# A change to a kernel

A Trainium2 kernel in raw Bass. Each change is traced through the code before it is run; then its result is given, and at the end why.

## The inputs

From the reference program:

~~~python
D_MODEL = 1024
BATCH = 1
SEQ = 256
DEPTH = 1
DEC_BATCH = 8
DEC_SEQ = 1
PAST_LEN = 2048
PAGE_SIZE = 128
N_META = 16
CONV_WIDTH = 31
D_CONV = D_MODEL
N_RET_HEADS = 4
RET_DK = D_MODEL // N_RET_HEADS
RET_DV = 2 * RET_DK
D_QK = N_RET_HEADS * RET_DK
D_V = N_RET_HEADS * RET_DV
CHUNK = 128
ROPE_BASE = 10000.0
N_GROUPS = 4
EXPERTS_PER_GROUP = 4
N_EXPERTS = N_GROUPS * EXPERTS_PER_GROUP
TOP_K_INNER = 2
D_EXPERT = D_MODEL // 2
EPS = 1e-6
D_IN = 2 * D_CONV + 2 * D_QK + 2 * D_V + 2 * D_MODEL
kernel_name = 'hybrid_conv_retention_hmoe_step'
_drawn_inputs = setup_inputs
def setup_inputs(seed: int = 0) -> dict:
    key = jax.random.key(seed)
    ks = jax.random.split(key, 32)
    def nrm(k, shape, scale):
        return jax.random.normal(k, shape, jnp.float32) * scale
    L = DEPTH
    return {
        'x_prompt': nrm(ks[0], (BATCH, SEQ, D_MODEL), 1.0),
        'x_sample': nrm(ks[1], (DEC_BATCH, DEC_SEQ, D_MODEL), 1.0),
        'state_ret': nrm(ks[2], (L, DEC_BATCH, N_RET_HEADS, RET_DK, RET_DV), 0.5),
        'state_conv': nrm(ks[3], (L, DEC_BATCH, CONV_WIDTH - 1, D_CONV), 0.5),
        'meta_tokens': nrm(ks[4], (N_META, D_MODEL), 1.0),
        'norm_mix_g': 1.0 + nrm(ks[5], (L, D_MODEL), 0.02),
        'w_in': nrm(ks[6], (L, D_MODEL, D_IN), D_MODEL ** -0.5),
        'b_gates': nrm(ks[7], (L, 2 * D_MODEL), 0.02),
        'conv_w': nrm(ks[8], (L, CONV_WIDTH, D_CONV), CONV_WIDTH ** -0.5),
        'conv_b': nrm(ks[9], (L, D_CONV), 0.02),
        'conv_ln_g': 1.0 + nrm(ks[10], (L, D_CONV), 0.02),
        'conv_ln_b': nrm(ks[11], (L, D_CONV), 0.02),
        'w_conv_out': nrm(ks[12], (L, D_CONV, D_MODEL), D_CONV ** -0.5),
        'ret_gn_g': 1.0 + nrm(ks[13], (L, D_V), 0.02),
        'w_ret_out': nrm(ks[14], (L, D_V, D_MODEL), D_V ** -0.5),
        'w_o': nrm(ks[15], (L, D_MODEL, D_MODEL), D_MODEL ** -0.5),
        'norm_ffn_g': 1.0 + nrm(ks[16], (L, D_MODEL), 0.02),
        'w_coarse': nrm(ks[17], (L, D_MODEL, N_GROUPS), D_MODEL ** -0.5),
        'b_coarse': nrm(ks[18], (L, N_GROUPS), 0.01),
        'w_fine': nrm(ks[19], (L, D_MODEL, N_EXPERTS), D_MODEL ** -0.5),
        'b_fine': nrm(ks[20], (L, N_EXPERTS), 0.01),
        'w_gate_e': nrm(ks[21], (L, N_EXPERTS, D_MODEL, D_EXPERT), D_MODEL ** -0.5),
        'w_up_e': nrm(ks[22], (L, N_EXPERTS, D_MODEL, D_EXPERT), D_MODEL ** -0.5),
        'w_down_e': nrm(ks[23], (L, N_EXPERTS, D_EXPERT, D_MODEL), D_EXPERT ** -0.5),
        'norm_final_g': 1.0 + nrm(ks[24], (D_MODEL,), 0.02),
    }
def setup_inputs(seed=0):
    import zlib
    import numpy as np
    out = dict(_drawn_inputs(seed))
    spreads = {}
    factors = {'b_gates': 8.0,
     'conv_ln_g': 19.187,
     'conv_ln_b': 18.75,
     'ret_gn_g': 21.54,
     'b_coarse': 22.365,
     'b_fine': 31.529,
     'norm_final_g': 7.822,
     'norm_ffn_g': 5.113}
    for name, (base, spread) in spreads.items():
        noise = np.random.default_rng([zlib.crc32(name.encode()), seed]).standard_normal(out[name].shape)
        drawn = base * np.exp(spread * noise) if base else spread * noise
        out[name] = __import__('jax').numpy.asarray(drawn.astype(out[name].dtype))
    for name, factor in factors.items():
        out[name] = (out[name] * factor).astype(out[name].dtype)
    return out
~~~

## The kernel

This version passes the check below. Parts that the changes do not touch are left out, as marked.

~~~python
import concourse.bass as bass
from concourse import mybir
from contextlib import ExitStack
import numpy as np
D = 1024
KT = D // 128
SEQ, NMETA, NSAMP = 256, 16, 8
TP = NMETA + SEQ
T = TP + NSAMP
TOKENS = [(0, 128), (128, 128), (256, T - 256)]
ARRIVAL = (0, 2, 1)
NH, DK, DV = 4, 256, 512
ET = NH * DV // 128
# ... lines 14 to 20 left out
CAP = 128
N = T - NMETA
MT = [(0, 128), (128, 128), (256, N - 256)]
OUT = slice(NMETA, T)
# ... lines 25 to 124 left out
FIRST = {}
# ... lines 126 to 145 left out
def laid_out_weights(A):
    cols = {"q": 2048, "k": 3072, "v": 4096, "glu_a": 0, "glu_b": 1024, "gret": 6144, "gate_a": 8192, "gate_b": 9216}
# ... lines 148 to 157 left out
        elif s in ("cout", "wo"):
            at = u[1] * 128
            piece = A["w_conv_out" if s == "cout" else "w_o"][0][:, at:at + 256]
        elif s in ("g", "u"):
# ... lines 162 to 180 left out
        elif s in ("q", "k", "v", "glu_b"):
            add((("m", w), "A"))
        elif s in ("glu_a", "cout", "wo"):
            add((("m", w), "D"))
        elif s in ("gate_b", "gate_a", "gret"):
# ... lines 186 to 257 left out
for _i, (_name, _f) in enumerate(TILES):
    _cnt[_f] += 1
    TILE[_name] = (_i, _f, _cnt[_f])
for _w, _u in enumerate(UNITS):
# ... lines 262 to 268 left out
def build(nc, A, W, L, H2, YD, C, C2, O):
# ... lines 270 to 272 left out
    with ctx:
# ... lines 274 to 282 left out
        xT = sb("xT", [128, KT, N])
# ... lines 284 to 286 left out
        sg = sb("sg", [128, 2, T])
        rstd = sb("rstd", [128, T])
# ... lines 289 to 298 left out
        with ExitStack() as mx:
            def mo(sets):
# ... lines 301 to 305 left out
                            out[n] = inner.enter_context(nc.sbuf_tensor(n, shape, dt))
                            size += -(-int(np.prod(shape[1:])) * 4 // 32) * 32
                    most = max(most, size)
                mx.enter_context(nc.sbuf_tensor(f"hold_{s[0][0]}", [128, most // 4], f32))
# ... lines 310 to 323 stand in the diff
            csamp = mx.enter_context(nc.sbuf_tensor("csamp", [128, KT, NSAMP], f32))
            R6 = mo([[("qk", [128, 2, 2, T], f32)], [("gsq", [128, 4, T], f32)]])
            R7 = mo([[("rot", [128, 2, 2, T], f32)], [("S_five", [128, 2, DV], f32)]])
            S_out = mx.enter_context(nc.sbuf_tensor("S_out", [128, 2, DV], f32))
            qm = mx.enter_context(nc.sbuf_tensor("qm", [128, KT, NSAMP, NSAMP], f32))
            utok = S_out
        with ExitStack() as me:
# ... lines 331 to 337 left out
            hs = KT * T * 4 * 2
# ... lines 339 to 344 left out
            x_hi, x_lo = mt("x_hi", [128, 2, KT, CAP], f32r), mt("x_lo", [128, 2, KT, CAP], f32r)
            ring_hi, ring_lo = [None] * ES, [None] * ES
            ring_hi[3], ring_lo[3] = mt("ring_hi3", [128, 2048], f32r), mt("ring_lo3", [128, 2048], f32r)
            room(early + [x_hi, x_lo, ring_hi[3], ring_lo[3]], hs + ET * T * 4 * 2)
# ... lines 349 to 358 left out
            pt = mt("pt", [128, 2, N], f32r)
# ... lines 360 to 367 left out
        for n, tt in enumerate((2, 0, 1)):
# ... lines 369 to 374 left out
        on_hi, on_lo, m_hi, m_lo = R1["on_hi"], R1["on_lo"], R1["m_hi"], R1["m_lo"]
        gb = R1["gb"]
        oT, stT, yb, ga = R2["oT"], R2["stT"], R2["yb"], R2["ga"]
        qT, kT, c_hi, c_lo = R3["qT"], R3["kT"], R3["c_hi"], R3["c_lo"]
        conv, S_ring, ln_sq = R4["conv"], R5["S_ring"], R5["ln_sq"]
# ... lines 380 to 408 left out
        hi_ready, lo_ready = sem("hi_ready"), sem("lo_ready")
# ... lines 410 to 415 left out
        y_ready, yhi_ready, ylo_ready = sem("y_ready"), sem("yhi_ready"), sem("ylo_ready")
        m_ready, mhi_ready, mlo_ready = sem("m_ready"), sem("mhi_ready"), sem("mlo_ready")
        cc_ready, csq_ready, cz_ready, chi_ready, clo_ready, csig_ready = (sem(n) for n in ("cc_ready", "csq_ready", "cz_ready", "chi_ready", "clo_ready", "csig_ready"))
# ... lines 419 to 496 left out
        def _(sp):
# ... lines 498 to 500 left out
            def load_weights(c):
                before = RAW_BEFORE[c]
                if before is None and c >= NCM:
                    sp.wait_ge(clo_ready, KT)
                elif before is not None:
                    if before < NCM:
                        sp.wait_ge(lo_ready, 2 * before + 2)
# ... lines 508 to 545 left out
        def _(pool):
# ... lines 547 to 586 left out
            pool.wait_ge(clo_ready, KT)
# ... lines 588 to 591 left out
            def clear_rows(rd):
# ... lines 593 to 596 left out
                pool.wait_ge(zeroed, 16 * -(-2 * N // CAP) * (rd + 1))
            clear_rows(0)
            pool.wait_ge(h2_out, 16 * 3)
            def gather(e, rd):
                pool.indirect_dma_start(xg[:, e % 2, :], None, H2, bass.IndirectOffsetOnAxis(ap=idx[:, e:e + 1], axis=0),
                                        bounds_check=N - 1, oob_is_err=False).then_inc(xg_in[e % 2], 16)
            def scatter(e, rd):
                evacuated(pool, ("dn", e, 1, rd))
                pool.indirect_dma_start(YD, bass.IndirectOffsetOnAxis(ap=idx[:, NE + e:NE + e + 1], axis=0), Y[:, e % 2, :], None,
                                        bounds_check=2 * N - 1, oob_is_err=False).then_inc(y_out[e % 2], 16)
# ... lines 607 to 626 left out
        def _(act):
# ... lines 628 to 632 left out
            def hi(w):
# ... lines 634 to 639 left out
                act.activation(part_view(w_hi, w), raw_view(w), ACT.Copy).then_inc(hi_ready, 1)
            def hi_chunk(k):
# ... lines 642 to 644 left out
                act.activation(ring_view(ring_hi, k), raw[raw_slot(c)][:, :].rearrange("p (k n) -> p k n", k=4),
                               ACT.Copy).then_inc(chunk_hi, 1)
            def squares(half):
                for tt, (t0, nt) in enumerate(MT):
# ... lines 649 to 658 left out
            def scaled(n):
                act.wait_ge(S_in[n % SLOTS], 16 * (n // SLOTS + 1))
                v = state(n)[:, :, :].rearrange("p t e -> p (t e)")
                act.activation(v, v, ACT.Copy, scale=GAMMA[n // 8]).then_inc(S_scaled, 1)
# ... lines 663 to 674 left out
            hi(0)
            act.wait_ge(vec_in, 16)
            for f in range(KT):
                seen(act, ("xt", f))
                act.activation(h_hi[:, f, :], bank(("xt", f))[:, 0:T], ACT.Copy,
                               scale=par[:, PAR["norm_mix"] + f:PAR["norm_mix"] + f + 1]).then_inc(hhi_ready, 1)
            hi(1)
            act.activation(pick[:, :], ident[0:80, 96:104], ACT.Copy).then_inc(pick_ready, 1)
            act.wait_ge(pick_ready, 1)
            act.activation(pick[0:24, :], ident[0:24, 16:24], ACT.Copy).then_inc(pick_ready, 1)
            act.activation(pick[32:56, :], ident[32:56, 48:56], ACT.Copy).then_inc(pick_ready, 1)
            for w in range(NMIX):
# ... lines 687 to 693 stand in the diff
                    for hf in range(2):
                        act.wait_ge(cdev_ready, hf + 1)
                        act.activation(ln_sq[:, 4 * hf:4 * hf + 4, OUT], conv[:, 4 * hf:4 * hf + 4, OUT], ACT.Square).then_inc(csq_ready, 1)
                for f in [f for f in range(ET) if ON_AT[f] == w]:
                    if f == 0:
                        seen(act, ("o", NH - 1, 3))
                        act.wait_ge(vlo_ready, NH)
                    if f == 7:
                        seen(act, ("S", NH - 1, 1))
# ... lines 703 to 713 stand in the diff
                        act.wait_ge(rot_ready, p - 1)
                    seen(act, ("m", w))
                    cols = OUT if s == "q" else slice(0, T)
                    free(act.activation(qk[:, p % 2, i % 2, cols], bank(("m", w))[:, cols], ACT.Copy,
                                        scale=1.0 if s == "q" else DK ** -0.5))
                if s == "v":
# ... lines 720 to 724 left out
                    free(act.activation(vT[:, i % 2, :], bank(("m", w))[:, 0:T], ACT.Copy))
                if s == "glu_b":
# ... lines 727 to 729 left out
                    free(act.activation(sg[:, i % 2, :], bank(("m", w))[:, 0:T], ACT.Sigmoid))
                if s == "gret":
# ... lines 732 to 736 left out
                if s == "ret" and i % 2 == 1:
                    seen(act, ("m", w))
                    if i == 1:
                        act.wait_ge(ylo_ready, ET)
                    free(act.activation(yb[:, i // 2, OUT], bank(("m", w))[:, OUT], ACT.Copy))
                if s == "gate_b":
# ... lines 743 to 745 left out
                if s == "gate_a":
# ... lines 747 to 749 left out
                if w == FIRST["q"]:
                    act.wait_ge(con_in, 16)
                if FIRST["v"] < w <= FIRST["v"] + 16:
                    j = w - 1 - FIRST["v"]
                    seen(act, ("vt", j))
                    b = bank(("vt", j))
                    act.activation(v_tok[j // 4][:, 0:2, j % 4 * 128:(j % 4 + 1) * 128], b[:, 0:256].rearrange("p (t n) -> p t n", t=2), ACT.Copy)
                    free(act.activation(v_tok[j // 4][0:24, 2, j % 4 * 128:(j % 4 + 1) * 128], b[0:24, 256:384], ACT.Copy))
                if STEP0 <= w < STEP0 + STEPS:
# ... lines 759 to 763 left out
                    if 4 <= k <= 16 and k % 4 == 0:
                        h = k // 4 - 1
                        for dt in range(2):
# ... lines 767 to 769 left out
                            free(act.activation(S_out[:, dt, :], bank(("S", h, dt))[:, :], ACT.Copy))
                    if k < 16 and k % 4 == 0:
# ... lines 772 to 784 left out
                        for q in (32, 0):
                            act.activation(P_two[q:q + 16, :], P[0:16, 416:432], ACT.Copy).then_inc(phi_ready, 1)
# ... lines 787 to 791 left out
                    if k >= 4 and k % 4 == 0 and k <= 16:
# ... lines 793 to 796 left out
                        for q in range(4):
                            ins = act.activation(osb[32 * q:32 * q + NSAMP, :], o_samp[32 * q:32 * q + NSAMP, :], ACT.Copy)
                        ins.then_inc(osb_ready, 1)
                    if k >= 5 and (k - 5) % 4 == 0 and k <= 17:
                        h = (k - 5) // 4
                        seen(act, ("ot", h))
                        free(act.activation(oT[:, 4 * h:4 * h + 4, TP:T],
                                            bank(("ot", h))[:, 0:32].rearrange("p (f n) -> p f n", f=4), ACT.Copy))
                    if k >= 6 and (k - 6) % 4 == 0 and k <= 18:
# ... lines 806 to 809 left out
                        act.activation(gsq[:, :, OUT], oT[:, 4 * h:4 * h + 4, OUT], ACT.Square).then_inc(osq_ready, 1)
# ... lines 811 to 816 left out
                    if k in (20, 21):
# ... lines 818 to 822 left out
                        free(act.activation(utok[0:PAD + NSAMP, q, :], bank(("ut", q))[0:PAD + NSAMP, :], ACT.Copy))
                if STEP0 - 1 <= w < STEP0 + 15 and (w - STEP0 + 1) % 4 == 0:
# ... lines 825 to 832 left out
                    act.activation(v_two[0:24, h % 2, :], v_tok[h][0:24, 2, :], ACT.Copy).then_inc(vhi_ready, 1)
                    act.activation(v_two[64:80, h % 2, :], v_tok[h][0:16, 2, :], ACT.Copy).then_inc(vhi_ready, 1)
# ... lines 835 to 839 left out
                if w == FIRST["cout"]:
# ... lines 841 to 844 left out
                if LN_SIG <= w < LN_SIG + 4:
                    act.wait_ge(cz_ready, 1)
                    for f in range(2 * (w - LN_SIG), 2 * (w - LN_SIG) + 2):
                        g = par[:, PAR["ln_g"] + f:PAR["ln_g"] + f + 1]
                        b = par[:, PAR["ln_b"] + f:PAR["ln_b"] + f + 1]
                        act.activation(ln_sq[:, f, OUT], conv[:, f, OUT], ACT.Silu, scale=g, bias=b).then_inc(csig_ready, 1)
# ... lines 851 to 857 stand in the diff
                if w == FIRST["wo"] + 5:
                    hi_chunk(1)
                if w == NMIX - 1:
                    hi_chunk(2)
            act.wait_ge(mcon_in, 16)
            act.activation(count_r[:, :], mcon[:, 0:256], ACT.Copy).then_inc(count_ready, 1)
# ... lines 864 to 873 left out
            for tt, (t0, nt) in enumerate(MT):
                act.wait_ge(h2_ready, 4 + tt)
                free(act.activation(xk[0:nt, tt, 512:1024], bank(("xk", 1, tt))[0:nt, :], ACT.Copy))
            def x_parts(e, rd):
                for hf in range(2):
                    seen(act, ("xp", e, hf, rd))
                    act.activation(x_hi[:, e % 2, 4 * hf:4 * hf + 4, :],
                                   bank(("xp", e, hf, rd))[:, :].rearrange("p (k c) -> p k c", k=4), ACT.Copy).then_inc(xhi_ready, 1)
            def experts_act(rd):
# ... lines 883 to 891 left out
                for e in range(NE + 1):
                    g = n_e + e
                    if e < NE:
# ... lines 895 to 899 left out
                        if e == 0:
                            evacuated(act, ("ws", rd))
# ... lines 902 to 904 left out
                    if e > 0:
# ... lines 906 to 908 left out
                        act.activation(aT_hi[:, :, :], bank(("tr", e - 1, rd))[:, :].rearrange("p (k c) -> p k c", k=4),
                                       ACT.Copy).then_inc(aThi_ready, 1)
# ... lines 911 to 943 left out
        def _(dve):
# ... lines 945 to 951 left out
            def lo(w):
# ... lines 953 to 955 left out
                dve.tensor_tensor(part_view(w_lo, w), raw_view(w), part_view(w_hi, w).bitcast(f32), ALU.subtract).then_inc(lo_ready, 1)
            def lo_chunk(k):
                dve.wait_ge(chunk_hi, k + 1)
                dve.tensor_tensor(ring_view(ring_lo, k), raw[raw_slot(NCM + k)][:, :].rearrange("p (k n) -> p k n", k=4),
                                  ring_view(ring_hi, k).bitcast(f32), ALU.subtract).then_inc(chunk_lo, 1)
# ... lines 961 to 970 left out
            def halved(src):
                n = KT
                while n > 1:
                    n //= 2
                    ins = dve.tensor_tensor(ln_sq[:, 0:n, OUT], src[:, 0:n, OUT], src[:, n:2 * n, OUT], ALU.add)
                    src = ln_sq
# ... lines 977 to 1007 left out
            for n_tt, tt in enumerate(ARRIVAL):
# ... lines 1009 to 1012 left out
            lo(0)
            dve.wait_ge(vec_in, 16)
            for f in range(KT):
                dve.wait_ge(hhi_ready, f + 1)
                free(dve.scalar_tensor_tensor(out=h_lo[:, f, :], in0=bank(("xt", f))[:, 0:T],
                                              scalar=par[:, PAR["norm_mix"] + f:PAR["norm_mix"] + f + 1],
                                              in1=h_hi[:, f, :].bitcast(f32), op0=ALU.mult, op1=ALU.subtract))
            lo(1)
            dve.tensor_tensor(wrg[:, :, :], wr, par[:, PAR["norm_ffn"]:PAR["norm_ffn"] + KT].rearrange("p (k a) -> p k a", a=1)
                              .broadcast_to([128, KT, 20]), ALU.mult).then_inc(wrg_ready, 1)
            cos2 = cst("cos").rearrange("p (a t) -> p a t", a=1).broadcast_to([128, 2, T])
            sin2 = cst("sin").rearrange("p (a t) -> p a t", a=1).broadcast_to([128, 2, T])
            for w in range(NMIX):
# ... lines 1026 to 1040 stand in the diff
                    evacuated(dve, ("m", w))
                    if p == 0:
                        dve.wait_ge(con_in, 16)
                    if p >= 1:
                        dve.wait_ge(rot_ready, p)
                    dve.tensor_tensor(rot[:, 0, :, cols], qk[:, p % 2, :, cols], cos2[:, :, cols], ALU.mult)
                    link(dve.tensor_tensor(rot[:, 1, :, cols], qk[:, p % 2, :, cols], sin2[:, :, cols], ALU.mult))
                    dve.tensor_tensor(dst[:, i - 1, cols], rot[:, 0, 0, cols], rot[:, 1, 1, cols], ALU.subtract)
                    dve.tensor_tensor(dst[:, i, cols], rot[:, 1, 0, cols], rot[:, 0, 1, cols], ALU.add).then_inc(rot_ready, 1)
                if s == "glu_a":
                    evacuated(dve, ("m", w - 2))
                    seen(dve, ("m", w))
                    free(dve.tensor_tensor(u[:, i, PAD:UW], bank(("m", w))[:, 0:T], sg[:, i % 2, :], ALU.mult))
                    n["u"] = 2 * (i // 2) - 1 if i % 2 == 0 else i
                if s == "gret":
                    evacuated(dve, ("m", w))
                    g = par[:, PAR["gn_g"] + i:PAR["gn_g"] + i + 1]
                    dve.scalar_tensor_tensor(out=oT[:, i, OUT], in0=oT[:, i, OUT], scalar=g, in1=sg[:, i % 2, OUT],
                                             op0=ALU.mult, op1=ALU.mult).then_inc(y_ready, 1)
                if s == "cout":
                    evacuated(dve, ("m", FIRST["gate_b"] + i))
                    dve.tensor_tensor(yb[:, i, OUT], yb[:, i, OUT], gb[:, i, OUT], ALU.mult).then_inc(gb_used, 1)
# ... lines 1063 to 1067 left out
                    dve.tensor_tensor(yb[:, i, OUT], yb[:, i, OUT], ga[:, i, OUT], ALU.add).then_inc(m_ready, 1)
                if s == "wo":
# ... lines 1070 to 1072 left out
                    free(dve.tensor_tensor(xT[:, i, :], bank(("m", w))[:, 0:N], xT[:, i, :], ALU.add))
# ... lines 1074 to 1103 left out
                if w == FIRST["v"]:
# ... lines 1105 to 1110 left out
                    for b in range(NSAMP):
                        last = dve.tensor_copy(qm[:, :, b, b:b + 1], qT[:, :, TP + b:TP + b + 1])
                    last.then_inc(qm_ready, 1)
                if STEP0 <= w < STEP0 + STEPS:
                    k = w - STEP0
                    if k < 16 and k % 4 == 0:
                        h = k // 4
                        dve.wait_ge(vhi_ready, 2 * h + 1)
                        dve.tensor_tensor(v_two[32:56, h % 2, :], v_tok[h][0:24, 2, :], v_two[0:24, h % 2, :].bitcast(f32),
                                          ALU.subtract).then_inc(vlo_ready, 1)
# ... lines 1121 to 1140 left out
                    if k < 16 and k % 4 == 0:
                        h = k // 4
                        dve.wait_ge(khi_ready, 2 * h + 2)
                        dve.scalar_tensor_tensor(out=k_two[64:80, :], in0=bank(("kt", h, 1))[0:16, 0:DK], scalar=kdecay[0:16, 2, h:h + 1],
                                                 in1=k_two[0:16, :].bitcast(f32), op0=ALU.mult, op1=ALU.subtract).then_inc(klo_ready, 1)
                        dve.wait_ge(phi_ready, 2 * h + 2)
                        dve.tensor_tensor(P_two[64:80, :], P[0:16, 416:432], P_two[0:16, :].bitcast(f32), ALU.subtract).then_inc(plo_ready, 1)
                    if k >= 6 and (k - 6) % 4 == 0 and k <= 18:
# ... lines 1149 to 1151 left out
                        mb = bank(("gm", h))[:, OUT].rearrange("p (a t) -> p a t", a=1).broadcast_to([128, 4, N])
                        v = oT[:, 4 * h:4 * h + 4, OUT]
                        free(dve.tensor_tensor(v, v, mb, ALU.subtract))
                    if k >= 7 and (k - 7) % 4 == 0 and k <= 19:
# ... lines 1156 to 1158 left out
                        rb = rstd[:, OUT].rearrange("p (a t) -> p a t", a=1).broadcast_to([128, 4, N])
                        v = oT[:, 4 * h:4 * h + 4, OUT]
# ... lines 1161 to 1164 left out
                if 0 < w - STEP0 <= KT:
                    f = w - STEP0 - 1
                    dve.scalar_tensor_tensor(out=conv[:, f, TP:T], in0=u[:, f, PAD + TP:UW], scalar=cw[:, f, CW - 1:CW],
# ... lines 1168 to 1174 left out
                if w == LN_MEAN:
                    seen(dve, ("lm",))
                    mb = bank(("lm",))[:, OUT].rearrange("p (a t) -> p a t", a=1).broadcast_to([128, 4, N])
                    for hf in range(2):
                        dve.tensor_tensor(conv[:, 4 * hf:4 * hf + 4, OUT], conv[:, 4 * hf:4 * hf + 4, OUT], mb, ALU.subtract).then_inc(cdev_ready, 1)
                    dve.wait_ge(cdev_ready, 2)
                    free(dve.nop())
                if w == LN_MEAN + 1:
                    dve.wait_ge(csq_ready, 2)
                    halved(ln_sq)
                if w == LN_VAR:
                    evacuated(dve, ("lv",))
                    link(dve.reciprocal(rstd[:, OUT], rstd[:, OUT]))
                    rb = rstd[:, OUT].rearrange("p (a t) -> p a t", a=1).broadcast_to([128, KT, N])
                    dve.tensor_tensor(conv[:, :, OUT], conv[:, :, OUT], rb, ALU.mult).then_inc(cz_ready, 1)
                    dve.wait_ge(cz_ready, 1)
# ... lines 1191 to 1197 stand in the diff
            dve.tensor_tensor(rs2[:, :], ssq2[:, :, 0], ssq2[:, :, 1], ALU.add).then_inc(std2_ready, 1)
            seen(dve, ("lg", 1))
            b = bank(("lg", 1))
            dve.tensor_tensor(lg[:, 0:2, :], b[:, 0:40].rearrange("p (t n) -> p t n", t=2), lg0[:, 0:2, :], ALU.add)
# ... lines 1202 to 1229 left out
            dve.tensor_tensor(ex, L4, v1.broadcast_to([128, 3, 4]), ALU.subtract).then_inc(ex_ready, 1)
# ... lines 1231 to 1245 left out
            first = step(dve.tensor_tensor(grouped(o1), grouped(o_all), of_group(og), ALU.mult))
# ... lines 1247 to 1250 left out
            d = step(dve.tensor_tensor(high, m2, m1, ALU.subtract))
# ... lines 1252 to 1325 left out
                free(dve.tensor_copy(wslot[:, :, :].rearrange("p v e -> p (v e)"), bank(("ws", rd))[:, 0:2 * NE]))
# ... lines 1327 to 1447 left out
            for k, (tt, j) in enumerate(FINAL):
# ... lines 1449 to 1451 left out
            for k, tt in enumerate((2, 0, 1)):
                scaled(k, tt)
        @block.tensor
        def _(pe):
            at = {"i": 0}
            def opened(name):
                i = TILE[name][0]
                assert i == at["i"], (name, TILES[at["i"]])
                at["i"] += 1
                if i >= BANKS:
                    evacuated(pe, TILES[i - BANKS][0])
                return banks[i % BANKS]
            def done(ins):
                ins.then_inc(tile_ready, 1)
            def passes(out, w, ks, x_hi, x_lo, k0=0, m=None, first=True, last=True):
                hi, lo = part_view(w_hi, w), part_view(w_lo, w)
                cols = slice(0, 128) if m is None else slice(m * 128, (m + 1) * 128)
                if w in (FIRST["cout"], FIRST["wo"]):
                    pe.wait_ge(lo_ready, w + 1)
                    for k in range(ks):
                        pe.wait_ge(clo_ready if w == FIRST["cout"] else mlo_ready, k + 1)
                        for j, (a, b) in enumerate(((hi, x_hi), (hi, x_lo), (lo, x_hi))):
                            ins = pe.matmul(out, a[:, k, cols], b[:, k, :], start=k == 0 and j == 0, stop=k == ks - 1 and j == 2)
                    return ins
                for k in range(ks):
                    for j, b in enumerate((x_hi, x_lo)):
                        pe.matmul(out, hi[:, k, cols], b[:, k0 + k, :], start=first and k == 0 and j == 0, stop=False)
                pe.wait_ge(lo_ready, w + 1)
                for k in range(ks):
                    ins = pe.matmul(out, lo[:, k, cols], x_hi[:, k0 + k, :], start=False, stop=last and k == ks - 1)
                return ins
            def first_part(k):
                hi, lo = part_view(w_hi, 0), part_view(w_lo, 0)
                out = banks[TILE[("m", 0)][0] % BANKS][:, 0:T]
                if k == 0:
                    pe.wait_ge(lo_ready, 1)
                    evacuated(pe, TILES[TILE[("m", 0)][0] - BANKS][0])
                evacuated(pe, ("xt", k))
                for j, (a, b) in enumerate(((hi, h_hi), (hi, h_lo), (lo, h_hi))):
# ... lines 1491 to 1498 left out
            for f in range(KT):
                b = opened(("xt", f))
                for n_tt, tt in enumerate(ARRIVAL):
# ... lines 1502 to 1506 left out
                done(ins)
                if f >= 5:
                    first_part(f - 5)
            opened(("m", 0))
            for k in range(3, KT):
                ins = first_part(k)
            done(ins)
# ... lines 1514 to 1516 left out
            def to_tokens(half):
                pe.wait_ge(wrg_ready, 1)
                outs = [opened(("xk", half, tt)) for tt in range(3)]
                b = opened(("lg", half))
                for fs in ((0, 1, 2), (3,)):
                    if fs == (3,):
                        evacuated(pe, ("m", FIRST["wo"] + 4 * half + 3))
                    for tt, (t0, nt) in enumerate(MT):
                        for f in fs:
                            ins = pe.transpose(outs[tt][0:nt, f * 128:(f + 1) * 128], xT[:, 4 * half + f, t0:t0 + nt], ident)
                        if fs == (3,):
                            done(ins)
                for tt, (t0, nt) in enumerate(MT):
# ... lines 1530 to 1532 left out
                done(ins)
# ... lines 1534 to 1545 left out
            for w in range(NMIX):
                s, i = UNITS[w]
                if w == FIRST["q"]:
                    pe.wait_ge(con_in, 16)
                pe.wait_ge(hi_ready, w + 1)
                if s == "ret":
                    if i == 0:
                        pe.wait_ge(ylo_ready, ET - 1)
                    if i == 1:
# ... lines 1555 to 1563 stand in the diff
                        xh, xl = c_hi, c_lo
                    if s == "wo":
# ... lines 1566 to 1573 stand in the diff
                if w == FIRST["wo"] + 4:
                    evacuated(pe, ("m", w - 2))
                    to_tokens(0)
                if FIRST["v"] < w <= FIRST["v"] + 16:
                    j = w - 1 - FIRST["v"]
                    evacuated(pe, ("m", w - 1))
                    b = opened(("vt", j))
                    for tt, (t0, nt) in enumerate(TOKENS):
                        ins = pe.transpose(b[0:nt, tt * 128:tt * 128 + 128], vT[:, j % 2, t0:t0 + nt], ident)
                    done(ins)
                if STEP0 <= w < STEP0 + STEPS:
                    k = w - STEP0
                    if 4 <= k <= 16 and k % 4 == 0:
# ... lines 1587 to 1591 left out
                        for dt in range(2):
                            b = opened(("S", h, dt))
                            for tt in range(2):
                                pe.matmul(b[:, :], k_tok[:, tt, dt * 128:(dt + 1) * 128], v_tok[h][:, tt, :], start=tt == 0, stop=False)
                            done(pe.matmul(b[:, :], k_two[:, dt * 128:(dt + 1) * 128], v_two[:, h % 2, :], start=False, stop=True))
                    if k < 16 and k % 4 == 0:
                        h = k // 4
                        pe.wait_ge(rot_ready, 8)
                        b = opened(("score", h))
# ... lines 1601 to 1607 left out
                        done(ins)
                        b = opened(("kt", h, 0))
# ... lines 1610 to 1613 left out
                        done(ins)
                        b = opened(("kt", h, 1))
                        for dt in range(2):
                            ins = pe.transpose(b[0:16, dt * 128:dt * 128 + 128], kT[:, 2 * h + dt, 256:272], ident)
                        done(ins)
                    if k < 16 and k % 4 == 1:
# ... lines 1620 to 1624 left out
                        for et in range(4):
                            b = opened(("o", h, et))
                            e0, col = et * 128, 0
                            for tt, (t0, nt) in enumerate(((0, 128), (128, 128))):
# ... lines 1629 to 1656 left out
                    if k >= 6 and (k - 6) % 4 == 0 and k <= 18:
# ... lines 1658 to 1660 left out
                        for et in range(4):
                            ins = pe.matmul(b[:, OUT], cst("mean_v"), oT[:, 4 * h + et, OUT], start=et == 0, stop=et == 3)
                        done(ins)
                    if k >= 7 and (k - 7) % 4 == 0 and k <= 19:
                        h = (k - 7) // 4
                        pe.wait_ge(osq_ready, h + 1)
                        b = opened(("gv", h))
                        for et in range(4):
                            ins = pe.matmul(b[:, OUT], cst("mean_v"), gsq[:, et, OUT], start=et == 0, stop=et == 3)
                        done(ins)
                    if k in (20, 21):
                        q = k - 20
                        evacuated(pe, ("m", FIRST["q"] - 1))
                        b = opened(("ut", q))
                        for f in range(4):
                            ins = pe.transpose(b[0:PAD + NSAMP, f * 128:(f + 1) * 128], u[:, 4 * q + f, TP:UW], ident)
                        done(ins)
                if w == LN_MEAN:
                    pe.wait_ge(csum_ready, 1)
                    b = opened(("lm",))
                    done(pe.matmul(b[:, OUT], cst("mean_d"), ln_sq[:, 0, OUT], start=True, stop=True))
                if w == LN_VAR:
                    pe.wait_ge(csum_ready, 2)
                    b = opened(("lv",))
                    done(pe.matmul(b[:, OUT], cst("mean_d"), ln_sq[:, 0, OUT], start=True, stop=True))
# ... lines 1686 to 1690 left out
            b = opened(("pos",))
            before, ones = count_r[:, 0:128], count_r[:, 128:256]
            for tt, (_, nt) in enumerate(MT):
# ... lines 1694 to 1697 left out
            for k, (_, nk) in enumerate(MT):
                ins = pe.matmul(b[:, 3 * NE:4 * NE], ones[0:nk, :], member[0:nk, k, :], start=k == 0, stop=k == 2)
            done(ins)
            turn_over(1)
            def rows_of_first(hf):
                pe.wait_ge(h2_ready, 3 * hf + 3)
                pe.wait_ge(first_ready, 1)
                b = opened(("xp", 0, hf, 0))
                for tt, (_, nt) in enumerate(MT):
# ... lines 1707 to 1710 left out
                done(ins)
            def find(rd):
                pe.wait_ge(A_ready, rd + 1)
                b = opened(("idx", rd))
                for c in range(2):
                    for tt in range(3):
                        ins = pe.matmul(b[:, 0:2 * NE], A_[:, c, tt, :], V_[:, c, tt, :, :].rearrange("p v e -> p (v e)"),
                                        start=c == 0 and tt == 0, stop=c == 1 and tt == 2)
                done(ins)
            def weigh(rd, b):
                pe.wait_ge(vw_ready, 1)
                for c in range(2):
                    for tt in range(3):
                        ins = pe.matmul(b[:, 0:2 * NE], A_[:, c, tt, :].bitcast(f32), VW[:, c, tt, :, :].rearrange("p v e -> p (v e)"),
                                        start=c == 0 and tt == 0, stop=c == 1 and tt == 2)
                done(ins)
            def last_places():
                pe.wait_ge(q_ready, 1)
                for i in range(2):
                    b = opened(("pt", i))
                    for tt, (t0, nt) in enumerate(MT):
                        ins = pe.transpose(b[:, t0:t0 + nt], Q[0:nt, i, tt, :], ident[0:nt, 0:nt])
                    done(ins)
            def last_part(i, tt, j):
                t0, nt = MT[tt]
                b = o_samp if (tt, j) == (1, 1) else bank(("fin", tt, j))
                for n_y, y in enumerate((x_hi, x_lo)):
# ... lines 1738 to 1740 left out
            def to_features(e, rd):
                pe.wait_ge(xg_in[e % 2], fetched(e, rd))
                for hf in range(2):
                    b = opened(("xp", e, hf, rd))
# ... lines 1745 to 1747 left out
                    done(ins)
            def stream(out, chunk, rd, xh, xl, first, last):
                k = rd * NCE + CHUNK_AT[chunk]
                pe.wait_ge(chunk_lo, k + 1)
                hi, lo = ring_view(ring_hi, k), ring_view(ring_lo, k)
                for kk in range(4):
                    for j, (a, b) in enumerate(((xh, hi), (xl, hi), (xh, lo))):
                        ins = pe.matmul(out, a[:, kk, :], b[:, kk, :], start=first and kk == 0 and j == 0,
                                        stop=last and kk == 3 and j == 2)
                return ins
            def experts_pe(rd):
                if not rd:
                    rows_of_first(0)
                find(rd)
                if not rd:
                    rows_of_first(1)
                slots = opened(("ws", rd))
                if rd:
                    weigh(rd, slots)
                    to_features(0, rd)
                for e in range(NE + 1):
                    if e < NE:
                        b = opened(("hg", e, rd))
                        evacuated(pe, ("xp", e, 0 if e == 0 and not rd else 1, rd))
                        for i in range(2):
                            if i == 1 and e == 0 and not rd:
                                weigh(rd, slots)
                                evacuated(pe, ("xp", e, 1, rd))
                            ins = stream(b[:, :], ("g", e, i), rd, x_hi[:, e % 2, 4 * i:4 * i + 4], x_lo[:, e % 2, 4 * i:4 * i + 4],
                                         i == 0, i == 1)
                            if i == 0:
                                ins.then_inc(half_used, 1)
                        done(ins)
                    if e == 0 and not rd:
                        last_places()
                    if e > 0:
                        evacuated(pe, ("hu", e - 1, rd))
                        b = opened(("tr", e - 1, rd))
                        for k in range(4):
                            ins = pe.transpose(b[:, k * 128:(k + 1) * 128], t_f[:, (e - 1) % 2, k * 128:(k + 1) * 128], ident)
                        done(ins)
                    if e + 1 < NE:
                        to_features(e + 1, rd)
                    if e < NE:
                        b = opened(("hu", e, rd))
                        for i in range(2):
                            ins = stream(b[:, :], ("u", e, i), rd, x_hi[:, e % 2, 4 * i:4 * i + 4], x_lo[:, e % 2, 4 * i:4 * i + 4],
# ... lines 1795 to 1797 left out
                        done(ins)
                    if e == NE and rd == 0:
                        evacuated(pe, ("dn", LAST[0], 0, 0))
                        for tt in (2, 0, 1):
                            opened(("fin", tt, 0))
                            done(last_part(0, tt, 0))
                    if e > 0:
                        evacuated(pe, ("tr", e - 1, rd))
                        for j in range(2):
                            b = opened(("dn", e - 1, j, rd))
                            done(stream(b[:, :], ("d", e - 1, j), rd, aT_hi, aT_lo, True, True))
# ... lines 1809 to 1813 left out
            for tt in (2, 0):
                opened(("fin", tt, 1))
                done(last_part(0, tt, 1))
# ... lines 1817 to 1862 left out
~~~

## The check

Each version is built for the chip and then run in the instruction-level simulator with its race detector on. The run must end, and the outputs must be finite and agree with the reference within bounds. A version can fail by a data race, a semaphore race, a deadlock, NaN or inf, wrong values, a read of memory that it has not written, or a refusal by the build. The simulator fills memory that was never written with NaN and refuses most reads of bytes that still belong to an earlier tile.

## Change 1, to the kernel above

~~~diff
--- before.py
+++ after.py
@@ -310,14 +310,14 @@
                 return out
             RH = mo([[("h_hi", [128, KT, T], f32r), ("h_lo", [128, KT, T], f32r)]])
             R1 = mo([mixer, [("x_tok", [128, 3, D], f32)],
-                     [("on_hi", [128, ET, T], f32r), ("on_lo", [128, ET, T], f32r)],
-                     [("m_hi", [128, KT, T], f32r), ("m_lo", [128, KT, T], f32r)],
+                     [("on_hi", [128, ET, N], f32r), ("on_room", [128, ET * (T - N)], f32), ("on_lo", [128, ET, N], f32r)],
+                     [("m_hi", [128, KT, N], f32r), ("m_lo", [128, KT, N], f32r)],
                      [("gb", [128, KT, T], f32)]])
             R2 = mo([[("oT", [128, ET, T], f32)], [("stT", [128, KT, 240], f32)],
                      [("yb", [128, KT, T], f32), ("ga", [128, KT, T], f32)]])
             R3 = mo([[("qT", [128, KT, T], f32), ("kT", [128, KT, T], f32)],
                      [("xs_tok", [128, 3, D], f32)],
-                     [("c_hi", [128, KT, T], f32r), ("c_lo", [128, KT, T], f32r)]])
+                     [("c_hi", [128, KT, N], f32r), ("c_lo", [128, KT, N], f32r)]])
             R4 = mo([[("conv", [128, KT, T], f32)]])
             R5 = mo([[("S_ring", [128, 4, 2, DV], f32)], [("ln_sq", [128, KT, T], f32)]])
             u = mx.enter_context(nc.sbuf_tensor("u", [128, KT, UW], f32))
@@ -687,7 +687,7 @@
                 s, i = UNITS[w]
                 if w == FIRST["wo"]:
                     act.wait_ge(m_ready, KT)
-                    act.activation(m_hi[:, KT - 1, OUT], yb[:, KT - 1, OUT], ACT.Copy).then_inc(mhi_ready, 1)
+                    act.activation(m_hi[:, KT - 1, :], yb[:, KT - 1, OUT], ACT.Copy).then_inc(mhi_ready, 1)
                 hi(w + 2)
                 if w == LN_MEAN + 1:
                     all_stored(act)
@@ -703,11 +703,11 @@
                     if f == 8:
                         seen(act, ("ot", NH - 1))
                     act.wait_ge(y_ready, f + 1)
-                    act.activation(on_hi[:, f, OUT], oT[:, f, OUT], ACT.Copy).then_inc(yhi_ready, 1)
+                    act.activation(on_hi[:, f, :], oT[:, f, OUT], ACT.Copy).then_inc(yhi_ready, 1)
                 if w > FIRST["cout"] and w < FIRST["cout"] + 8:
                     f = w - 1 - FIRST["cout"]
                     act.wait_ge(m_ready, f + 1)
-                    act.activation(m_hi[:, f, OUT], yb[:, f, OUT], ACT.Copy).then_inc(mhi_ready, 1)
+                    act.activation(m_hi[:, f, :], yb[:, f, OUT], ACT.Copy).then_inc(mhi_ready, 1)
                 if s in ("q", "k"):
                     p = (0 if s == "q" else 4) + i // 2
                     if i % 2 == 0 and p >= 2:
@@ -851,7 +851,7 @@
                 if LN_OUT < w <= LN_OUT + 4:
                     for f in range(2 * (w - LN_OUT - 1), 2 * (w - LN_OUT)):
                         act.wait_ge(csig_ready, f + 1)
-                        act.activation(c_hi[:, f, OUT], ln_sq[:, f, OUT], ACT.Copy).then_inc(chi_ready, 1)
+                        act.activation(c_hi[:, f, :], ln_sq[:, f, OUT], ACT.Copy).then_inc(chi_ready, 1)
                 if w == FIRST["wo"] + 4:
                     squares(0)
                     hi_chunk(0)
@@ -1026,15 +1026,15 @@
                 s, i = UNITS[w]
                 if w == FIRST["wo"]:
                     dve.wait_ge(mhi_ready, KT)
-                    dve.tensor_tensor(m_lo[:, KT - 1, OUT], yb[:, KT - 1, OUT], m_hi[:, KT - 1, OUT].bitcast(f32), ALU.subtract).then_inc(mlo_ready, 1)
+                    dve.tensor_tensor(m_lo[:, KT - 1, :], yb[:, KT - 1, OUT], m_hi[:, KT - 1, :].bitcast(f32), ALU.subtract).then_inc(mlo_ready, 1)
                 lo(w + 2)
                 for f in [f for f in range(ET) if ON_AT[f] == w]:
                     dve.wait_ge(yhi_ready, f + 1)
-                    dve.tensor_tensor(on_lo[:, f, OUT], oT[:, f, OUT], on_hi[:, f, OUT].bitcast(f32), ALU.subtract).then_inc(ylo_ready, 1)
+                    dve.tensor_tensor(on_lo[:, f, :], oT[:, f, OUT], on_hi[:, f, :].bitcast(f32), ALU.subtract).then_inc(ylo_ready, 1)
                 if w > FIRST["cout"] and w < FIRST["cout"] + 8:
                     f = w - 1 - FIRST["cout"]
                     dve.wait_ge(mhi_ready, f + 1)
-                    dve.tensor_tensor(m_lo[:, f, OUT], yb[:, f, OUT], m_hi[:, f, OUT].bitcast(f32), ALU.subtract).then_inc(mlo_ready, 1)
+                    dve.tensor_tensor(m_lo[:, f, :], yb[:, f, OUT], m_hi[:, f, :].bitcast(f32), ALU.subtract).then_inc(mlo_ready, 1)
                 if s in ("q", "k") and i % 2 == 1:
                     p = (0 if s == "q" else 4) + i // 2
                     dst, cols = (qT, OUT) if s == "q" else (kT, slice(0, T))
@@ -1191,7 +1191,7 @@
                 if LN_OUT < w <= LN_OUT + 4:
                     for f in range(2 * (w - LN_OUT - 1), 2 * (w - LN_OUT)):
                         dve.wait_ge(chi_ready, f + 1)
-                        dve.tensor_tensor(c_lo[:, f, OUT], ln_sq[:, f, OUT], c_hi[:, f, OUT].bitcast(f32), ALU.subtract).then_inc(clo_ready, 1)
+                        dve.tensor_tensor(c_lo[:, f, :], ln_sq[:, f, OUT], c_hi[:, f, :].bitcast(f32), ALU.subtract).then_inc(clo_ready, 1)
             for tt in range(2):
                 gained(1, tt)
             dve.wait_ge(ssq_ready, 6)
@@ -1555,9 +1555,9 @@
                         pe.wait_ge(ylo_ready, ET)
                     if i % 2 == 0:
                         b = opened(("m", w + 1))
-                        passes(b[:, OUT], w, 8, on_hi[:, :, OUT], on_lo[:, :, OUT], last=False)
+                        passes(b[:, OUT], w, 8, on_hi[:, :, :], on_lo[:, :, :], last=False)
                     else:
-                        done(passes(b[:, OUT], w, 8, on_hi[:, :, OUT], on_lo[:, :, OUT], k0=8, first=False))
+                        done(passes(b[:, OUT], w, 8, on_hi[:, :, :], on_lo[:, :, :], k0=8, first=False))
                 elif w > 0:
                     xh, xl = h_hi, h_lo
                     if s == "cout":
@@ -1566,8 +1566,10 @@
                         xh, xl = m_hi, m_lo
                     b = opened(("m", w))
                     if s == "wo":
-                        done(passes(b[:, 0:N], w, 8, xh[:, :, OUT], xl[:, :, OUT]))
-                    elif s in ("q", "gret", "gate_a", "gate_b", "cout"):
+                        done(passes(b[:, 0:N], w, 8, xh, xl))
+                    elif s == "cout":
+                        done(passes(b[:, OUT], w, 8, xh, xl))
+                    elif s in ("q", "gret", "gate_a", "gate_b"):
                         done(passes(b[:, OUT], w, 8, xh[:, :, OUT], xl[:, :, OUT]))
                     else:
                         done(passes(b[:, 0:T], w, 8, xh, xl))
~~~

### Trace

1. The diff, hunk by hunk. Constants: T = 16+256+8 = 280, N = 264, OUT = 16:280, KT = 8, ET = 16.
   - Region R1: `on_hi`, `on_lo`, `m_hi`, `m_lo` go from 280 to 264 columns; a filler `on_room` of 16*16 f32 is put between `on_hi` and `on_lo`. `gb` stays at 280.
   - Region R3: `c_hi`, `c_lo` go to 264 columns; `qT`, `kT`, `xs_tok` stay.
   - ACT: the writes of `m_hi`, `on_hi`, `c_hi` take the whole row instead of OUT.
   - DVE: the writes of `m_lo`, `on_lo`, `c_lo` likewise, as does their reading of the hi parts.
   - PE: `ret`, `wo` and `cout` take whole rows; `cout` gets its own branch. No semaphore changes.

2. Shapes of the ACT and DVE operands. `m_hi[:, f, :]` is [128, 264] and `yb[:, f, OUT]` is [128, 264]; the same holds for the `on` and `c` pairs. For `on_hi[:, f, :]`, f runs to 15 within ET = 16. All operands stay in SBUF, f32 or f32r at 4-byte addresses, so nothing there is illegal.

3. Shapes on PE. For `wo`, `b[:, 0:N]` receives `x_hi[:, k, :]` of 264 columns. For `cout`, `b[:, OUT]` is 264 columns against 264. For `ret`, `on_hi[:, k0+k, :]` with k0 = 8 and k = 7 reaches row 15. For `cout`, `xh, xl = c_hi, c_lo` is assigned just above. `q`, `gret`, `gate_a`, `gate_b` still slice `h_hi` by OUT, and `h_hi` keeps 280 columns. Every column read by the new matmuls is written by the matching activation or subtraction. No unwritten column enters.

4. The layout. `mo` enters each tensor of a set in turn, adds `-(-prod*4 // 32) * 32` bytes, and finally holds `most` bytes. The sets of one region are therefore alternatives over the same bytes. Part of `mo` is left out, but the running `size` and `most` fit only that arrangement.
   - `on`: before, hi 0..17920 and lo 17920..35840. Now hi 16*264*4 = 16896, room 256*4 = 1024, so lo again starts at 17920 and ends at 34816.
   - `m`: before, hi 0..8960 and lo 8960..17920. Now hi 8*264*4 = 8448, so lo is 8448..16896.
   - `gb`: 8*280*4 = 8960, at 0..8960, unchanged.
   - `c`: hi 0..8448, lo 8448..16896; before, the boundary was at 8960, which is also the end of `qT`.

5. `on_hi` against the tiles under it. Row f now lies at f*1056..(f+1)*1056, before at f*1120..(f+1)*1120. Does any row reach bytes earlier than it did? The end (f+1)*1056 is below (f+1)*1120, so row f lies only within the bytes that rows up to f spanned before, and the waits at f = 0, 7 and 8 stand ahead of those rows in ACT's order. For `on_lo` the base is the same and the pitch is smaller, so the same arithmetic holds.

6. `gb` against `on_hi`. `gb[7]` is 7840..8960, and `on_hi[8]` now begins at 8448, so the last odd `ret` unit's data lies under it. The evacuation lines of `gate_b` are left out, but the sigmoid needs the result of a `gate_b` matmul, issued after the `ret` ones if that block follows. The Trainium skill's page on TensorE states that MATMULs start and complete in program order. Nothing shown contradicts that order here.

7. `m_hi` against `gb`. `m_hi[f]` ends at (f+1)*1056, so it covers only `gb` rows up to f. ACT writes it after `act.wait_ge(m_ready, f + 1)`, and `m_ready` counts the DVE add that follows the product with `gb[:, f]`. Row f is finished with by then.

8. `m_lo` against `gb`. `m_lo[0]` lies at 8448..9504. `gb[7]` starts at 7840, and (8448-7840)/4 = 152, so `m_lo[0, 0:128]` sits on `gb[7, 152:280]`. Before, `m_lo` began exactly where `gb` ended. Is `gb[7]` consumed before `m_lo[0]` is written? Take C = FIRST["cout"] and run DVE's loop:
   - w = C: `yb[:, 0, OUT] * gb[:, 0, OUT]`, then the add gives m_ready = 1.
   - w = C+1: f = 0. ACT passes `m_ready >= 1`, writes `m_hi[0]`, mhi_ready = 1. DVE passes `mhi_ready >= 1` and writes `m_lo[:, 0, :]`, before this iteration's own `cout` body with i = 1.
   - w = C+4: f = 3 is written, and `gb[4]` is read.
   - w = C+7: f = 6 is written, then `dve.tensor_tensor(yb[:, 7, OUT], yb[:, 7, OUT], gb[:, 7, OUT], ALU.mult)` reads columns 16..279 of `gb[7]`.
   The read comes six units after the overwrite, on the same engine.

9. Could `gate_b` write `gb[7]` after the overwrite and so repair it? Before using row i, DVE has `evacuated(dve, ("m", FIRST["gate_b"] + i))`. The index shows eight consecutive units. If that block came after `cout` in ACT's order, ACT at C+1 would wait for `m_ready` 1, which waits for a `gate_b` evacuation still behind it in ACT's queue, and the earlier version would hang. So `gb[7]` is written first, `m_lo[0]` lands on it, and no later write restores it.

10. What kind of failure is it? ACT's write of `gb[7]` precedes its write of `m_hi[0]` on a strict FIFO queue, whose increment DVE waits for. Between DVE's write and its later read stand ACT round trips: `mhi_ready` 2 follows `m_ready` 2, which a DVE instruction issued after the `m_lo[0]` write increments. The accesses are ordered, just ordered wrongly. The bytes are finite f32r residuals, so the read is not of unwritten memory.

11. Size of the error. For the 128 features of row 7 and columns 152..279, the sigmoid gate is replaced by the rounding remainder of `yb[0] - m_hi[0]`, close to zero. The gated retention term vanishes there, and `yb[7]` feeds `wo` for all 1024 outputs and then the expert routing. That is far above rounding.

12. `c_lo` against `qT`. `c_lo[0]` now overlaps `qT[7]` by 512 bytes. Its write waits for `chi_ready`, and `c_hi` already lay over all of `qT`. With the LN chain's `csig_ready` and `cz_ready` behind it, whether the last `qT` read is over depends on unit numbers left out; `c_hi[0]` rests on the same event. `xs_tok` takes 12288 bytes, and both versions cover it from `c_hi` into `c_lo`.

13. Space only shrinks within each set, so the allocation does not grow.

14. Forecast: the overlap of `m_lo[0]` with `gb[7]` is certain on every schedule, ordered and finite, so the run should end with wrong numbers. A rival is the simulator objecting to the aliased bytes, since `gb` is read while holding `m_lo` data; a race report is less likely because semaphores join the accesses. `on_room` keeps `on_lo` in place, but no filler does so for `m_lo`.

Verdict before the run: it gives wrong values (chance of passing: 4 in 100).

### Result

The version read memory that it had not written, or went out of bounds.

~~~text
RuntimeError: Attempt to read data for sbuf tensor gb (id: 45) accessed memory that's potentially conflicting with
  - m_lo (line 306, 
~~~

## Trying a fix

Step 8 found it: `m_lo[0]` starts at 8448, inside `gb[7]` (7840..8960), which the message's read of `gb` against `m_lo` reflects; its text is cut after "line 306, ". `m_lo` must start at 8960 again. `c_lo` lost the same boundary against `qT`, so both need filler.

~~~diff
--- before.py
+++ after.py
@@ -312,5 +312,5 @@
             R1 = mo([mixer, [("x_tok", [128, 3, D], f32)],
                      [("on_hi", [128, ET, N], f32r), ("on_room", [128, ET * (T - N)], f32), ("on_lo", [128, ET, N], f32r)],
-                     [("m_hi", [128, KT, N], f32r), ("m_lo", [128, KT, N], f32r)],
+                     [("m_hi", [128, KT, N], f32r), ("m_room", [128, KT * (T - N)], f32), ("m_lo", [128, KT, N], f32r)],
                      [("gb", [128, KT, T], f32)]])
             R2 = mo([[("oT", [128, ET, T], f32)], [("stT", [128, KT, 240], f32)],
@@ -318,5 +318,5 @@
             R3 = mo([[("qT", [128, KT, T], f32), ("kT", [128, KT, T], f32)],
                      [("xs_tok", [128, 3, D], f32)],
-                     [("c_hi", [128, KT, N], f32r), ("c_lo", [128, KT, N], f32r)]])
+                     [("c_hi", [128, KT, N], f32r), ("c_room", [128, KT * (T - N)], f32), ("c_lo", [128, KT, N], f32r)]])
             R4 = mo([[("conv", [128, KT, T], f32)]])
             R5 = mo([[("S_ring", [128, 4, 2, DV], f32)], [("ln_sq", [128, KT, T], f32)]])
~~~

Each filler takes 8*16*4 = 512 bytes, so both lo tensors start at 8448 + 512 = 8960 and end at 17408, below the former 17920; no region grows. Each `m_hi[f]` stays within `gb` rows up to f. The remaining risk is `gb[7]` over `on_hi[8]`, which likely holds because `gate_b` seems to follow `ret`, or a conflict behind left-out lines. A pass is much likelier than not. Chance of passing: 92 in 100.

The patched version passed the check.

The pass bears out the `m_room` part: `m_lo` starts at 8960 again, where `gb` ends, which cures the overlap without added waits. The patched version was not run on a chip. It gives up 512 bytes of shrinkage in each of two sets, while the dense rows stay. "so both need filler" goes too far: no run tested `c_room` alone, and its need rests on left-out lines, as does the forecast's `gate_b` order.

## Why change 1 failed

The deciding rule is the check's: it refuses most reads of bytes that another tile of the same memory has taken since, even when the two accesses are ordered and the bytes are finite. Before the change, the 280-column `m_hi` filled exactly the 8960 bytes of `gb`, so its width alone kept `m_lo` clear of row 7. A chip would compute wrong values (not run): by the code, the multiplication would take residuals for the values of `gb[7]`.

The trace in hindsight. Steps 8 and 9 found the real overlap, and their numbers recount correctly. Steps 10 and 14 then forecast the wrong kind of failure. Step 10 says "The bytes are finite f32r residuals, so the read is not of unwritten memory." That is true of the bytes, but it does not settle the memory check, which as printed also "refuses most reads of bytes that still belong to an earlier tile". The run stops at the read, before any output is compared. Step 14 listed this as a rival and ranked it below wrong values.

In step 10's semaphore chain `m_ready` 2 comes from a later DVE add, not from the `m_lo[0]` write itself, so it leans on DVE's order.

Step 12 left `c_lo` over `qT[7]` open. The patched version removes that shift with `c_room`.

To carry over. When a tile in a set of aliased tiles shrinks, recompute the rows of that tile and the place of every later tile in that set, both against the last reads of the sets that they overwrite and against the first writes of the sets that overwrite them. If an ordered overwrite is found under this check, expect the read itself to be refused before values are compared.
